# A change to a kernel

A Trainium2 kernel in raw Bass. Each change is traced through the code before it is run; then its result is given, and at the end why.

## The inputs

From the reference program:

~~~python
D_MODEL = 1024
BATCH = 1
SEQ = 512
DEPTH = 2
N_MIXERS = 2
N_NSA_LAYERS = (DEPTH + 1) // 2
N_HGRN_LAYERS = DEPTH // 2
NSA_HEADS = 16
NSA_KV_GROUPS = 4
NSA_GROUP_SIZE = NSA_HEADS // NSA_KV_GROUPS
NSA_HEAD_DIM = D_MODEL // NSA_HEADS
NSA_Q_DIM = NSA_HEADS * NSA_HEAD_DIM
NSA_KV_DIM = NSA_KV_GROUPS * NSA_HEAD_DIM
NSA_IN_DIM = NSA_Q_DIM + 6 * NSA_KV_DIM + 3 * NSA_HEADS
CMP_BLOCK = 32
CMP_STRIDE = 16
SEL_BLOCK = 64
N_SELECT = 8
WINDOW = 512
Q_BLOCK = 32
FORCED_SCORE = 1.0e4
REL_BUCKETS = 32
REL_MAX_DISTANCE = 1024
HGRN_EXPAND = 128
HGRN_HEADS = D_MODEL // HGRN_EXPAND
HGRN_KEY_DIM = HGRN_EXPAND
HGRN_VALUE_DIM = D_MODEL // HGRN_HEADS
HGRN_F_DIM = HGRN_HEADS * HGRN_KEY_DIM
HGRN_IN_DIM = 2 * HGRN_F_DIM + 2 * D_MODEL
HGRN_CHUNK = 32
MOE_GROUPS = 4
MOE_EXPERTS_PER_GROUP = 4
MOE_EXPERTS = MOE_GROUPS * MOE_EXPERTS_PER_GROUP
MOE_TOP_K = 2
MOE_FF = 512
MOE_ROW_BLOCK = 128
NORM_EPS = 1e-6
HEAD_DIM = 64
D_FF = 2752
A_HEADS = 6
A_WIDTH = 384
def setup_inputs(seed=0):
    out = dict(first_inputs(seed))
    for name, value in second_inputs(seed + 1).items():
        if name != "x":
            out[name + "_2"] = value
    return out
def setup_inputs(seed=0):
    import zlib
    import numpy as np
    out = dict(_drawn_inputs(seed))
    spreads = {}
    factors = {'norm_g': 3.33,
     'nsa_q_gain': 8.0,
     'nsa_k_gain': 8.0,
     'nsa_cmp_pe': 6.578,
     'hgrn_lower_bounds': 7.655,
     'hgrn_out_gain': 6.9,
     'ffn1_norm_2': 3.292,
     'rwkv_a0_2': 2.866,
     'rwkv_k_k_2': 8.0,
     'rwkv_k_a_2': 4.81,
     'rwkv_ln_w_2': 5.805,
     'rwkv_ln_b_2': 8.0,
     'rwkv_vres_mu_2': 44.427,
     'rwkv_v0_2': 67.989,
     'dsa_kv_norm_2': 8.0,
     'ffn2_norm_2': 4.671,
     'final_norm_2': 22.117}
    for name, (base, spread) in spreads.items():
        noise = np.random.default_rng([zlib.crc32(name.encode()), seed]).standard_normal(out[name].shape)
        drawn = base * np.exp(spread * noise) if base else spread * noise
        out[name] = jnp.asarray(drawn.astype(out[name].dtype))
    for name, factor in factors.items():
        out[name] = (out[name] * factor).astype(out[name].dtype)
    return out
~~~

## The kernel

This version passes the check below. Parts that the changes do not touch are left out, as marked.

~~~python
from contextlib import ExitStack
from itertools import chain
import numpy as np
import concourse.bass as bass
from concourse import mybir
ALU = mybir.AluOpType
ACT = mybir.ActivationFunctionType
F32 = mybir.dt.float32
F32R = mybir.dt.float32r
I32 = mybir.dt.int32
AX = mybir.AxisListType.X
NEG = -1.0e30
# ... lines 13 to 16 left out
ARENA = 26240
# ... lines 18 to 48 left out
    def mark(self, *key):
        self.n += self.step
        if key:
            self.table[key] = self.n
        return self.sem, self.step
    def also(self, *key):
        self.table[key] = self.n
    def at(self, *key):
        return self.sem, self.table[key] if self.final else 0
# ... lines 58 to 60 left out
    def wait_ge(self, sem, value):
        if value > self.known.get(id(sem), 0):
            self.known[id(sem)] = value
            self.e.wait_ge(sem, value)
# ... lines 65 to 80 left out
    def take(self, key, *ends):
        i = self.n % len(self.bufs)
        self.n += 1
        self.place[key], self.before_it[key], self.ends[i] = i, self.ends[i], ends
        return self.bufs[i]
    def buf(self, key):
        return self.bufs[self.place.get(key, 0)]
    def before(self, key):
        return [signal.at(*event) for signal, *event in self.before_it[key]]
# ... lines 90 to 103 left out
def build(nc, T, out):
    ctx = ExitStack()
    with ctx:
# ... lines 107 to 115 left out
        xT = sb("xT", [128, 8, 512])
        hflat, hflat_r = both("hT", 4096)
        hT, hTr = (x[:, :].rearrange("p (k t) -> p k t", k=8) for x in (hflat, hflat_r))
# ... lines 119 to 134 left out
        sp = Engine(sem("sp_none"))
# ... lines 136 to 162 left out
            def take(self, key, *ends):
                return all_banks.take((self.stage, key), *ends)
            def buf(self, key):
                return all_banks.buf((self.stage, key))
            def before(self, key):
                return all_banks.before((self.stage, key))
# ... lines 169 to 191 left out
        def sm(name, a=0, b=None):
            o, w = SOFF[name]
            return small[:, o + a:o + (w if b is None else b)]
# ... lines 195 to 197 left out
        ident, ones, blk = cn("ident"), cn("ones"), cn("blk")
# ... lines 199 to 201 left out
        rs_row = arena[:, ARENA - 512:ARENA]
# ... lines 203 to 213 left out
        def tiles_job(src, kt=8, n=4):
            return (src, n * kt * 128, [(j * kt * 128 + k * 128, min(4, kt - k) * 128) for j in range(n)
                                        for k in range(0, kt, 4)])
        def halves_job(src, order=(1, 0)):
            return (src, 4096, [(j * 1024 + half * 512, 512) for half in order for j in range(4)])
        def rows_job(src, width):
            return (src, 8 * width, [(k * width, width) for k in range(8)])
        def fetch(s, key, src, cols, *ends):
            buf, arrived = slots.take(key, *ends)
            for end in slots.before(key):
                sp.wait_ge(*end)
# ... lines 225 to 236 left out
        def cut_hi(a, c, i):
            c, i = cut_at(c, i)
            if c is None:
                return
            j, off, w = c.pieces[i]
            src, arrived = slots.buf((c.name, "job", j))
            act.wait_ge(*arrived.at(c.name, "job", j))
            hi, _ = pairs.take((c.name, i), (pe, c.name, "used", i))
            for end in pairs.before((c.name, i)):
                act.wait_ge(*end)
            a.activation(hi[:, 0:w], src[:, off:off + w], ACT.Copy).then_inc(*act.mark(c.name, "hi", i))
        def cut_lo(v, c, i):
            c, i = cut_at(c, i)
            if c is None:
                return
            j, off, w = c.pieces[i]
            src, _ = slots.buf((c.name, "job", j))
            hi, lo = pairs.buf((c.name, i))
            dve.wait_ge(*act.at(c.name, "hi", i))
            v.tensor_tensor(lo[:, 0:w], src[:, off:off + w], hi[:, 0:w].bitcast(F32), ALU.subtract) \
                .then_inc(*dve.mark(c.name, "lo", i))
        def lin3_pe(p, c, ps, pieces, name, count, rh, rl, end, kt=8, ready=None, first=0, stacked=False):
            for i in range(first, first + count):
                bank = ps.take((*name, i), end(i))
                for e in ps.before((*name, i)):
                    pe.wait_ge(*e)
                for k in range(kt):
                    if k % 4 == 0:
                        n = next(pieces)
                        hi, lo = pairs.buf((c.name, n))
                        pe.wait_ge(*dve.at(c.name, "lo", n))
                    if ready is not None:
                        pe.wait_ge(*ready(k))
                    cs = slice(k % 4 * 128, k % 4 * 128 + 128)
                    p.matmul(bank, hi[:, cs], rh[:, k, :], start=k == 0, stop=False, skip_group_check=True)
                    if stacked and k == kt - 1:
                        t = p.matmul(bank, lo[0:64, cs], rh[0:64, k, :], start=False, stop=True, skip_group_check=True)
                    else:
                        p.matmul(bank, hi[:, cs], rl[:, k, :], start=False, stop=False, skip_group_check=True)
                        t = p.matmul(bank, lo[:, cs], rh[:, k, :], start=False, stop=k == kt - 1, skip_group_check=True)
                    if k % 4 == 3 or k == kt - 1:
                        t.then_inc(*pe.mark(c.name, "used", n))
                pe.also(*name, i)
        def two3_pe(p, c, ps, pieces, name, tiles, rh, rl, end, by, ready):
            bank = [ps.take((*name, i), end(i)) for i in tiles]
            n = [[next(pieces) for _ in tiles] for _ in range(2)]
            for j, i in enumerate(tiles):
                for e in ps.before((*name, i)):
                    pe.wait_ge(*e)
            for at in range(0, 8, by):
                for j, i in enumerate(tiles):
                    piece = n[at // 4][j]
                    hi, lo = pairs.buf((c.name, piece))
                    pe.wait_ge(*dve.at(c.name, "lo", piece))
                    for k in range(at, at + by):
                        pe.wait_ge(*ready(k))
                        cs = slice(k % 4 * 128, k % 4 * 128 + 128)
                        p.matmul(bank[j], hi[:, cs], rh[:, k, :], start=k == 0, stop=False, skip_group_check=True)
                        p.matmul(bank[j], hi[:, cs], rl[:, k, :], start=False, stop=False, skip_group_check=True)
                        t = p.matmul(bank[j], lo[:, cs], rh[:, k, :], start=False, stop=k == 7, skip_group_check=True)
                    if k % 4 == 3:
                        t.then_inc(*pe.mark(c.name, "used", piece))
                    if k == 7:
                        pe.also(*name, i)
        def tok3_pe(p, c, ps, pieces, name, width, rh, rl, end, ready=None):
# ... lines 302 to 305 left out
            for k in range(8):
# ... lines 307 to 309 left out
                if ready is not None:
                    pe.wait_ge(*ready(k))
# ... lines 312 to 333 left out
        def rms_act(a, name, ps, m, dst, bias=None, split=False):
            for k in range(8):
                if k > 1:
                    act.wait_ge(*pe.at(name, "ssq", k - 2))
                a.activation(m.sq[k % 2], xT[:, k, :], ACT.Square).then_inc(*act.mark(name, "sq", k))
# ... lines 339 to 349 left out
        def rms_dve(v, name, m, dst, gain, bias=None, lo=None):
# ... lines 351 to 372 left out
            else:
                for k in range(8):
                    v.scalar_tensor_tensor(out=dst[:, k, :], in0=xT[:, k, :], scalar=gain[:, k:k + 1], in1=m.rs,
                                           op0=ALU.mult, op1=ALU.mult).then_inc(*dve.mark(name, "whole", k))
        class Norm(Stage):
            def __init__(self, name, gain, resid):
                self.name, self.gain, self.resid = name, gain, resid
                ar = Arena(AEND - 6144, AEND)
                self.sq, self.acc, self.diag = [ar.f(512), ar.f(512)], ar.f(512), ar.f(4, 128)
                self.lo = ar.r(8, 512)
        def norm_act(a, m, k):
            n = m.name
            act.wait_ge(*m.resid(k))
            if m.gain is not None:
                a.activation(hTr[:, k, :], xT[:, k, :], ACT.Identity, scale=m.gain[:, k:k + 1]) \
                    .then_inc(*act.mark(n, "hi", k))
            if k > 1:
                act.wait_ge(*pool.at(n, "sum", k - 2))
            a.activation(m.sq[k % 2], xT[:, k, :], ACT.Square).then_inc(*act.mark(n, "sq", k))
        def norm_dve(v, m, k):
            n = m.name
            dve.wait_ge(*act.at(n, "hi", k))
# ... lines 395 to 407 stand in the diff
        def norm_col_pe(p, m, ps):
            n = m.name
            bank = ps.take((n, "col"), (act, n, "root"))
            for e in ps.before((n, "col")):
                pe.wait_ge(*e)
            pe.wait_ge(*pool.at(n, "sum", 7))
            for t4 in range(4):
                t = p.matmul(bank[:, t4:t4 + 1], m.acc[:, t4 * 128:t4 * 128 + 128], ones[:, 0:1], start=True, stop=True,
                             skip_group_check=True)
            t.then_inc(*pe.mark(n, "col"))
        def norm_col_act(a, m, ps):
            n = m.name
            act.wait_ge(*pe.at(n, "col"))
            a.activation(rs_root, ps.buf((n, "col"))[:, 0:4], ACT.Sqrt, scale=1.0 / 1024, bias=eps) \
                .then_inc(*act.mark(n, "root"))
        def norm_col_dve(v, m):
# ... lines 424 to 427 left out
            v.tensor_tensor(m.diag, ident.unsqueeze(1).to_broadcast([128, 4, 128]),
                            rs_col.unsqueeze(2).to_broadcast([128, 4, 128]), ALU.mult).then_inc(*dve.mark(n, "diag"))
        def norm_row_pe(p, m, ps):
            n = m.name
            bank = ps.take((n, "row"), (act, n, "row"))
            for e in ps.before((n, "row")):
                pe.wait_ge(*e)
            pe.wait_ge(*dve.at(n, "diag"))
            p.matmul(bank, ones, m.diag.rearrange("p a b -> p (a b)"), start=True, stop=True, skip_group_check=True) \
                .then_inc(*pe.mark(n, "row"))
        def norm_row_act(a, m, ps):
            n = m.name
            act.wait_ge(*pe.at(n, "row"))
            a.activation(rs_row, ps.buf((n, "row")), ACT.Copy).then_inc(*act.mark(n, "row"))
# ... lines 442 to 448 left out
        def group_act(a, key, ps, src, sq, rs, n):
            a.activation(sq, src, ACT.Square).then_inc(*act.mark(*key, "sq"))
            act.wait_ge(*pe.at(*key, "ssq"))
            a.activation(rs, ps.buf((*key, "ssq"))[:, 0:sq.shape[-1]], ACT.Sqrt, scale=1.0 / n, bias=eps) \
                .then_inc(*act.mark(*key, "root"))
        def group_dve(v, key, dst, src, rs, gain):
# ... lines 455 to 457 left out
            if gain is None:
                v.tensor_tensor(dst, src, rs, ALU.mult).then_inc(*dve.mark(*key, "normed"))
            else:
                v.scalar_tensor_tensor(out=dst, in0=src, scalar=gain, in1=rs, op0=ALU.mult, op1=ALU.mult) \
                    .then_inc(*dve.mark(*key, "normed"))
        def factors_pe(p, bank, sq, count, at):
            for i in at:
                for t4 in range(4):
                    o = 2 * (t4 * count + i)
# ... lines 467 to 474 stand in the diff
                bank = ps.take(("ada", j, at), (act, "ada row", j, at))
                for e in ps.before(("ada", j, at)):
                    pe.wait_ge(*e)
                for s, (j, sl) in enumerate(group):
                    src, arrived = slots.buf(("ada", j, sl)) if group in late else pre.slices[sl]
                    w = src.rearrange("p (k c) -> p k c", k=8)
                    pe.wait_ge(*arrived.at("ada", j, sl))
                    pe.wait_ge(*dve.at("cond"))
                    for k in range(8):
                        c = k % 4 * 32
                        t = p.matmul(bank[c:c + 32, :], condz[:, k, 31 - s:63 - s], w[:, k, :], start=k < 4 and s == 0,
                                     stop=k > 3 and s == n - 1, skip_group_check=True)
                    t.then_inc(*pe.mark("ada", j, sl))
                    yield
                    yield
                    if s < n - 1:
                        yield
                bank = ps.take(("ada col", j, at), (dve, "ada", j, at))
                for e in ps.before(("ada col", j, at)):
                    pe.wait_ge(*e)
                pe.wait_ge(*act.at("ada row", j, at))
                for m in range(4):
                    t = p.matmul(bank[:, m:m + 4 * n - 3:4], arow[:, m * 128:m * 128 + 128], which[:, 0:n], start=True,
                                 stop=True, skip_group_check=True)
                t.then_inc(*pe.mark("ada col", j, at))
                yield
        def ada_act(a, ps, groups):
            for group in groups:
                i, (j, at) = adas.index(group), group[0]
                for _ in range(3 * len(group) - 2):
                    yield
                act.wait_ge(*pe.at("ada", *group[-1]))
                if i:
                    act.wait_ge(*pe.at("ada col", *adas[i - 1][0]))
                a.activation(arow, ps.buf(("ada", j, at)), ACT.Copy).then_inc(*act.mark("ada row", j, at))
                yield
                yield
        def ada_dve(v, ps, groups):
            for group in groups:
                n, (j, at) = len(group), group[0]
                for _ in range(3 * n - 1):
                    yield
                dve.wait_ge(*pe.at("ada col", j, at))
                v.tensor_tensor(modv[:, j, at * 4:at * 4 + 4 * n], ps.buf(("ada col", j, at))[:, 0:4 * n],
                                sm("ada_b", j * 24 + at * 4, j * 24 + at * 4 + 4 * n), ALU.add) \
                    .then_inc(*dve.mark("ada", j, at))
                if (j, 3) in group:
                    dve.chain()
                    v.scalar_tensor_tensor(out=Acol[:, j, :], in0=modv[:, j, 8:16], scalar=1.0,
                                           in1=sm("norm_g", 8 * j, 8 * j + 8), op0=ALU.add, op1=ALU.mult) \
                        .then_inc(*dve.mark("ada all", j))
                yield
        pre = Stage("pre")
        ar = Arena()
        Rb = ar.f(16, 512)
        pre.slices = [(arena[:, 4096 + i * SLOT:4096 + (i + 1) * SLOT], weights_in[NSLOT + i]) for i in range(4)]
        ar = Arena(20480)
        pre.sq, pre.rs, pre.tmp = [ar.f(512), ar.f(512)], ar.f(512), [ar.f(512), ar.f(512)]
        arow = arena[:, ARENA - 1152:ARENA - 640]
        pre.rrow, pre.OH, pre.tbl = ar.f(640), ar.f(640), ar.f(16)
        pre.z = arena[:, 0:4096].rearrange("p (k t) -> p k t", k=8)
        pre.ps = Banks("pre")
        pre.cuts = None
        def pre_sp(s, cuts):
            s.dma_start(small[:, 0:EARLY], T["small"][:, 0:EARLY]).then_inc(*consts_in.mark("all"))
            s.dma_start(const[:, :], T["const"]).then_inc(*consts_in.mark("all"))
            s.dma_start(xT[:, :, :], T["x"]).then_inc(*x_in.mark("all"))
            for j, sl in chain(*early):
                dst, arrived = pre.slices[sl]
                s.dma_start(dst, T["ada"][j * 6 + sl]).then_inc(*arrived.mark("ada", j, sl))
            fetch_job(s, cuts, 0)
            fetch_job(s, cuts, 1)
            for dst, src in ((small[:, EARLY:], T["small"][:, EARLY:]), (masks[:, :, :], T["masks"]),
# ... lines 548 to 555 stand in the diff
            for k in range(8):
# ... lines 557 to 563 stand in the diff
            for hf in range(2):
                bank = pre.ps.take(("row", hf), (dve, "pre", "row", hf))
                for e in pre.ps.before(("row", hf)):
                    pe.wait_ge(*e)
                p.matmul(bank[0:16, 0:320], pre.tbl[0:33, :], pre.OH[0:33, hf * 320:hf * 320 + 320], start=True,
                         stop=True, skip_group_check=True).then_inc(*pe.mark("pre", "row", hf))
        def pre_act(a, cuts):
# ... lines 571 to 578 stand in the diff
                    act.wait_ge(*pe.at("pre", "ssq", k - 2))
# ... lines 580 to 594 stand in the diff
            v.memset(qeps, 64e-6).then_inc(*dve.mark())
            v.memset(ceps, -1.0e20).then_inc(*dve.mark("pre", "consts"))
            v.memset(condz, 0.0).then_inc(*dve.mark())
            dve.wait_ge(*consts_in.at("all"))
            v.tensor_reduce(which, ident.rearrange("p (a s) -> p s a", a=4)[:, 0:6, :], AX, ALU.add).then_inc(*dve.mark())
# ... lines 600 to 616 stand in the diff
                    dve.wait_ge(*dve.at("pre", "lo", k - 2))
                v.tensor_scalar(pre.tmp[k % 2], pre.z[:, k, :], Acol[:, 0, k:k + 1], modv[:, 0, k:k + 1], ALU.mult, ALU.add) \
                    .then_inc(*dve.mark("pre", "whole", k))
            def low(k):
                dve.wait_ge(*act.at("pre", "h", k))
# ... lines 622 to 627 stand in the diff
                dve.wait_ge(*pe.at("pre", "row", hf))
                v.tensor_copy(pre.rrow[0:16, hf * 320:hf * 320 + 320], pre.ps.buf(("row", hf))[0:16, 0:320]) \
                    .then_inc(*dve.mark("pre", "row", hf))
        nsa = Stage("nsa")
        ar = Arena()
        ar.at = 8192
        nsa.hl = Arena().r(8, 512)
        nsa.q = ar.f(8, 512)
        nsa.ks, nsa.kw = ar.f(2, 512), ar.f(2, 512)
        nsa.vt = ar.f(4, 512)
        nsa.gate = ar.f(4, 48)
        nsa.kcmp, nsa.vcmp = ar.f(2, 32), ar.f(2, 128)
        nsa.hid = ar.f(4, 32)
        nsa.pev = ar.f(2)
        nsa.qr, nsa.qs, nsa.qneg = ar.f(8, 4, 2), ar.f(8, 4, 2), ar.f(8, 4, 2)
        mark = ar.at
        nsa.kcf, nsa.vcf = ar.f(1056), ar.f(1056)
# ... lines 645 to 651 stand in the diff
            s.dma_start(bass.AP(skew.tensor, 8 * side * 82048, [[82048, 8], [641, 128], [1, 640]]),
                        bass.AP(rdram.tensor, 8 * side * 640, [[640, 8], [0, 128], [1, 640]])).then_inc(*skewed[side].mark("all"))
        def bias_load(s, side):
            sp.wait_ge(*skewed[side].at("all"))
# ... lines 656 to 658 left out
        def nsa_norm(i):
            dst = (nsa.ks if i < 2 else nsa.kw)[:, i % 2, :] if i < 4 else nsa.q[:, i - 4, :]
            return dst, sm("k_gain", 1, 2) if i < 2 else sm("k_gain", 2, 3) if i < 4 else sm("q_gain")
        def nsa_proj_sp(s):
            fetch_job(s, nsa.cuts, 2)
            sp.wait_ge(*dve.at("pre", "row", 1))
# ... lines 665 to 670 left out
            sp.wait_ge(*pe.at("nsa", "raw", 0))
            bias_load(s, 0)
            for side in range(2):
                fetch(s, ("cmp1", side), T["cmp1"][side], SLOT, (pe, "nsa", "cmp1", side))
            sp.wait_ge(*pe.at("nsa", "v"))
            bias_load(s, 1)
        def nsa_proj_pe(p):
            def q_sums(i):
                bank = nsa.ps.take(("q sums", i), (act, "nsa", "q root", i))
                for e in nsa.ps.before(("q sums", i)):
                    pe.wait_ge(*e)
# ... lines 682 to 689 stand in the diff
                        lambda _: (act, "nsa", "norm", i, "sq"))
                if 0 < i < 5:
                    group_pe(p, ("nsa", "norm", i - 1), nsa.ps, blk, nsa.raw[(i - 1) % 2][0])
# ... lines 693 to 695 left out
            lin3_pe(p, nsa.cuts, nsa.ps, pieces, ("nsa", "gates"), 1, hTr, nsa.hl, lambda _: (act, "nsa", "sigmoid"))
# ... lines 697 to 700 left out
            for t4 in range(4):
                t = p.transpose(bank[:, t4 * 48:t4 * 48 + 48], nsa.raw[0][0][0:48, t4 * 128:t4 * 128 + 128],
                                ident[0:48, 0:48])
            t.then_inc(*pe.mark("nsa", "gates turned"))
            tok3_pe(p, nsa.cuts, nsa.ps, pieces, ("nsa", "v"), 512, hTr, nsa.hl, lambda t4: (dve, "nsa", "v", t4))
            for side, buf in enumerate((nsa.kcf, nsa.vcf)):
# ... lines 707 to 712 left out
                pe.wait_ge(*act.at("nsa", "raw", 3))
# ... lines 714 to 720 left out
                pe.wait_ge(*dve.at("nsa", "row", side))
# ... lines 722 to 736 left out
        def nsa_proj_act(a):
            c = nsa.cuts
            for i in range(4):
                cut_hi(a, c, 2 * i + 3)
                cut_hi(a, c, 2 * i + 4)
                act.wait_ge(*pe.at("nsa", "raw", i))
                a.activation((nsa.kc if i < 2 else nsa.vc)[:, i % 2, :], nsa.ps.buf(("nsa", "raw", i)), ACT.Copy) \
                    .then_inc(*act.mark("nsa", "raw", i))
            def squares(i):
# ... lines 746 to 749 left out
                else:
                    a.activation(nsa_norm(i)[0], bank, ACT.Identity, scale=nsa_norm(i)[1]).then_inc(*act.mark())
# ... lines 752 to 798 left out
        def nsa_proj_dve(v):
            c = nsa.cuts
            dve.wait_ge(*inputs_in.at("all"))
            for buf, of in ((nsa.kcf, "pe_k"), (nsa.vcf, "pe_v")):
                v.tensor_copy(buf[:, 1024:1056], sm(of)).then_inc(*dve.mark())
# ... lines 804 to 807 left out
            def norm(i):
                dst, gain = nsa_norm(i)
# ... lines 810 to 824 left out
                v.tensor_copy(nsa.vt[:, t4, :], nsa.ps.buf(("nsa", "v", t4))).then_inc(*dve.mark("nsa", "v", t4))
            for side in range(2):
# ... lines 827 to 829 left out
                v.tensor_copy(nsa.raw[0][0][0:65, 0:128], nsa.ps.buf(("cmp1", side))[0:65, 0:128]) \
                    .then_inc(*dve.mark("nsa", "row", side))
# ... lines 832 to 844 left out
            v.tensor_scalar(z, y, -1.0, None, ALU.mult).then_inc(*dve.mark("nsa", "q factor"))
        ar.at = mark
# ... lines 847 to 852 left out
        att.ps = banks(0, 1, 2, 3, 4, 5)
        att.ada = banks(6)
        att.out = banks(7)
        att.lo = arena_r[:, 8192:12288].rearrange("p (k t) -> p k t", k=8)
# ... lines 857 to 927 left out
        def att_act(a, cuts):
# ... lines 929 to 952 left out
            def values(u):
                tile, b, qt = att.units[u]
                if b == 2 and qt == 3:
                    act.wait_ge(*pe.at("att", "values", u))
                    a.activation(hTr[:, tile, :], att.out.buf(tile), ACT.Copy).then_inc(*act.mark("att", "o hi", tile))
# ... lines 958 to 967 left out
        def att_dve(v, cuts):
# ... lines 969 to 1008 left out
            def scale(u):
# ... lines 1010 to 1054 left out
                pool.wait_ge(*act.at("nsa", "q root", tile + 4))
# ... lines 1056 to 1067 left out
        def res_pe(p, m, moe):
            pe.also("edge", m.name)
            pieces = iter(range(16))
            for i in range(8):
                lin3_pe(p, m.cuts, m.ps, pieces, (m.name, "out"), 1, m.hi, m.lo, lambda i: (dve, m.name, "out", i), first=i,
                        ready=(lambda k: dve.at("att", "o lo", k)) if i == 0 else None)
# ... lines 1074 to 1088 left out
        def res_dve(v, m, gate, moe):
            edge(dve, m.name)
            route_early_dve(v, moe)
            for i in range(8):
# ... lines 1093 to 1095 left out
                v.scalar_tensor_tensor(out=xT[:, i, :], in0=m.ps.buf((m.name, "out", i)), scalar=gate[:, i:i + 1],
                                       in1=xT[:, i, :], op0=ALU.mult, op1=ALU.add).then_inc(*dve.mark(m.name, "out", i))
# ... lines 1098 to 1397 left out
            g.tensor_tensor(m.acc, m.sq[0], m.sq[1], ALU.add).then_inc(*pool.mark(n, "sum", 0))
# ... lines 1399 to 1402 left out
                g.tensor_tensor(m.acc, m.acc, m.sq[k % 2], ALU.add).then_inc(*pool.mark(n, "sum", k))
        def moe_act(a, m, norm=None, cuts=None):
# ... lines 1405 to 1418 left out
            for t4 in range(1, 4):
                for hf in range(2):
                    act.wait_ge(*pe.at(n, "row", t4, hf))
                    a.activation(m.rows[:, t4, hf * 512:hf * 512 + 512], m.rps.buf((t4, hf)), ACT.Copy,
                                 scale=m.rs[:, t4:t4 + 1]).then_inc(*act.mark(n, "row", t4, hf))
# ... lines 1424 to 1498 left out
        def moe_dve(v, m, norm=None, cuts=None):
# ... lines 1500 to 1702 left out
        hg.hl = Arena(ARENA - 4096).r(8, 512)
        hg.root, hg.rs = tiny[:, 44:48], tiny[:, 48:52]
# ... lines 1705 to 1708 left out
        hg.raw = Arena(2560).f(1024)
# ... lines 1710 to 1714 left out
        hg.after, hg.diag1 = hg.places[:, 0:128], hg.places[:, 288:320]
# ... lines 1716 to 1722 left out
        hg.AT, hg.ke, hg.sq, hg.St = ar.f(512), ar.f(384), ar.f(512), [ar.f(128) for _ in range(3)]
        hg.X = [hflat[:, i * 2048:i * 2048 + 2048] for i in range(2)]
        hg.cuts = Cuts("hgrn", [rows_job(T["hgrn"][i], 512) for i in range(4)]
                       + [tiles_job(T["hgrn"][4 + i]) for i in range(4)])
        hg.ps = Banks("hgrn")
# ... lines 1728 to 1732 left out
        hg.cuts.next = hg.out
# ... lines 1734 to 1798 left out
        def hg_proj_pe(p):
# ... lines 1800 to 1808 left out
            pieces = iter(range(len(hg.cuts.pieces)))
            def ready(k):
                return dve.at("hgrn", "x lo", k)
            tok3_pe(p, hg.cuts, hg.ps, pieces, ("hgrn", "f", 0), 512, hTr, hg.hl, lambda t4: (act, "hgrn", "f", 0, t4),
                    ready=ready)
# ... lines 1814 to 1936 left out
        def hg_scan_pe(p):
# ... lines 1938 to 1968 left out
            def near(h):
# ... lines 1970 to 1973 left out
                blocks(bank, 0, hg.kx[h % 2], hg.q[:, h, :]).then_inc(*pe.mark("hgrn", "diag", h))
# ... lines 1975 to 2100 left out
        def hg_scan_act(a):
# ... lines 2102 to 2106 left out
            def turned(h):
                act.wait_ge(*pe.at("hgrn", "k", h))
                if h > 1:
                    act.wait_ge(*dve.at("hgrn", "weighted", h - 2, 6))
                    act.wait_ge(*pe.at("hgrn", "diag", h - 2))
# ... lines 2112 to 2208 left out
        def hg_scan_dve(v):
# ... lines 2210 to 2316 left out
            for s, (t, half) in enumerate(hg.parts):
                if s > 3:
                    cut_lo(v, c, s + 3)
                if half:
                    dve.wait_ge(*pe.at("hgrn", "out", t))
                    v.scalar_tensor_tensor(out=xT[:, t, :], in0=hg.outs.buf(t), scalar=modv[:, 2, 16 + t:17 + t],
                                           in1=xT[:, t, :], op0=ALU.mult, op1=ALU.add).then_inc(*dve.mark("hgrn", "out", t))
        def hg_pool(g):
# ... lines 2325 to 2329 left out
            def qe(h):
                pool.wait_ge(*dve.at("hgrn", "weighted", h, 6))
                pool.wait_ge(*pe.at("hgrn", "diag", h))
# ... lines 2333 to 2363 left out
        def ffn_pe(p, m):
            n, nm = m.name, m.norm
            pieces = iter(range(len(m.cuts.pieces)))
# ... lines 2367 to 2375 left out
            for part, kt in enumerate(m.kt):
                if part:
                    lin3_pe(p, m.cuts, m.ps, pieces, (n, "gu", part), m.gu[part], hTr, nm.lo, emptied(part))
                lin3_pe(p, m.cuts, m.ps, pieces, (n, "down", part), 8, m.gh, m.gl, lambda i: (dve, n, "down", part, i), kt,
                        ready=lambda k: dve.at(n, "g lo", part, k), stacked=part == 2)
        def ffn_act(a, m, then):
# ... lines 2382 to 2402 left out
            for part, kt in enumerate(m.kt):
                for i in range(m.gu[part]):
                    cut_hi(a, c, next(ahead))
                    cut_hi(a, c, next(ahead))
# ... lines 2407 to 2414 left out
                        gate_up(0, 2)
                for i in range(8):
                    cut_hi(a, c, next(ahead))
# ... lines 2418 to 2423 stand in the diff
            def last_half():
                low, high = slice(0, 64), slice(64, 128)
                sg, su, bank = m.sg[1], m.su[1], m.ps.buf((n, "gu", 2, 10))
                dve.wait_ge(*pe.at(n, "gu", 2, 10))
                dve.chain()
                v.tensor_tensor(sg[low], bank[low], rs_row[low], ALU.mult).then_inc(*dve.mark(n, "gate", 2, 5))
                v.tensor_tensor(su[low], bank[high], rs_row[high], ALU.mult).then_inc(*dve.mark(n, "up", 2, 5))
# ... lines 2431 to 2436 left out
            def gate_up(part, i):
# ... lines 2438 to 2443 left out
                if i % 2 == 0:
                    dve.chain()
                    v.tensor_tensor(sg, bank, rs_row, ALU.mult).then_inc(*dve.mark(n, "gate", part, f))
                else:
                    dve.chain()
                    v.tensor_tensor(su, bank, rs_row, ALU.mult).then_inc(*dve.mark(n, "up", part, f))
# ... lines 2450 to 2455 left out
            for part, kt in enumerate(m.kt):
                for i in range(m.gu[part]):
# ... lines 2458 to 2463 left out
                    elif i == 2:
                        dve.wait_ge(*act.at(m.norm.name, "row"))
# ... lines 2466 to 2481 left out
        def mix_plan(l):
# ... lines 2483 to 2526 left out
            early, late = slot_bufs[1], slot_bufs[0]
# ... lines 2528 to 2599 left out
        def mix_proj_sp(s, m):
            fetch_jobs(s, m.cuts)
            sp.wait_ge(*pe.at(m.name, "index", 3, 7))
            s.dma_start(m.rot, T["rot"]).then_inc(*rot_in.mark(m.name))
            for eng in (pe, act, dve):
                sp.wait_ge(*eng.at("edge", m.name + " shift"))
            s.dma_start(m.decay, T["ret"]).then_inc(*decay_in.mark(m.name))
        def mix_proj_pe(p, m):
            n, nm = m.name, m.norm
            pieces = iter(range(len(m.cuts.pieces)))
# ... lines 2610 to 2647 left out
        def mix_proj_act(a, m):
            n, c = m.name, m.cuts
            side = index_act(a, m)
            for s in range(len(m.order) + 2):
                first, second = mix_cuts(m, s)
                for i in first:
                    cut_hi(a, c, i)
                if 0 < s <= len(m.order):
                    i = m.order[s - 1]
                    if i is None:
                        for t4 in range(4):
                            act.wait_ge(*pe.at(n, "tok"))
                            a.activation(m.rv[:, t4, :], m.ps.buf((n, "tok", t4))[:, 0:256], ACT.Identity,
                                         scale=rs_col[:, t4:t4 + 1]).then_inc(*act.mark(n, "tok", t4))
# ... lines 2662 to 2687 left out
                if s > 1:
# ... lines 2689 to 2692 left out
                    elif i is not None and i not in range(10, 25):
# ... lines 2694 to 2696 left out
                        a.activation(o[rows], x[rows], ACT.Identity, scale=keep[rows]).then_inc(*act.mark(n, "kept", i))
# ... lines 2698 to 2700 left out
        def mix_proj_dve(v, m):
            n, c = m.name, m.cuts
            side = index_dve(v, m)
            def scaled(i):
                if i is None:
                    for t4 in range(4):
                        dve.wait_ge(*act.at(n, "tok", t4))
                        col = rs_col[:, t4:t4 + 1]
# ... lines 2709 to 2723 left out
                else:
                    v.tensor_tensor(m.dsts[i], bank, rs_row, ALU.mult).then_inc(*dve.mark(n, "proj", i))
# ... lines 2726 to 2732 left out
            for s in range(len(m.order) + 3):
                first, second = mix_cuts(m, s)
                for i in first:
                    cut_lo(v, c, i)
                if s == 3:
                    dve.wait_ge(*act.at(m.norm.name, "row"))
# ... lines 2739 to 2749 left out
                if s == 1:
# ... lines 2751 to 2753 left out
                    v.tensor_scalar(m.omu[:, 10:11], sm("vmu"), -1.0, 1.0, ALU.mult, ALU.add).then_inc(*dve.mark(n, "kept"))
# ... lines 2755 to 2907 left out
        def index_act(a, m):
            n = m.name
            u = 0
            for qt in range(1, 4):
                w = (qt + 1) * 128
                for h in range(8):
# ... lines 2914 to 2918 left out
                    a.activation(m.rel[u % 2][:, 0:w], m.ps.buf(("index", qt, h))[:, 0:w], ACT.Relu,
                                 scale=0.125 * 8 ** -0.5).then_inc(*act.mark(n, "relu", qt, h))
# ... lines 2921 to 3060 left out
        def dsa_dve(v, m):
# ... lines 3062 to 3074 left out
            def scale(u):
# ... lines 3076 to 3088 left out
            def take(key, *end):
                bank = ps.take(key, *end)
                for e in ps.before(key):
                    pe.wait_ge(*e)
                return bank
# ... lines 3094 to 3268 left out
        def head_pe(p, m, i):
# ... lines 3270 to 3272 left out
            def take(what, end):
                bank = [m.cps.take((what, i, r), end(r)) for r in range(2)]
                for r in range(2):
                    for e in m.cps.before((what, i, r)):
                        pe.wait_ge(*e)
                return bank
# ... lines 3279 to 3299 left out
            for k in range(1, 6):
                bank = take(("TX", k), lambda r: ((dve if r else act), n, "TX", i, k))
                pe.wait_ge(*dve.at(n, "T", i, k - 1))
# ... lines 3303 to 3361 left out
        def head_dve(v, m, i):
# ... lines 3363 to 3370 left out
            def update(what, k, *key):
                dve.wait_ge(*pe.at(n, *key))
                for hh in range(2):
                    v.copy_predicated(TT[:, hh], each(masks[:, k, 0:64], 4), quarter(ps.buf((what, i, hh)))) \
                        .then_inc(*dve.mark(n, "T", i, k))
# ... lines 3376 to 3401 left out
            def take(key, *end):
                bank = ps.take(key, *end)
                for e in ps.before(key):
                    pe.wait_ge(*e)
                return bank
# ... lines 3407 to 3581 left out
        def mix_out_dve(v, m):
# ... lines 3583 to 3617 left out
            for s in range(4, 16):
# ... lines 3619 to 3621 left out
                if ks[0] == 3:
# ... lines 3623 to 3625 left out
                    v.tensor_tensor(xT[:, i, :], m.ps.buf(("out", i)), xT[:, i, :], ALU.add).then_inc(*dve.mark(c.name, "out", i))
# ... lines 3627 to 3659 left out
        def mix_out_sp(s, m, c):
            for j, name in enumerate((" chunks", " rwkv norm")):
                for eng in (pe, act, dve):
                    sp.wait_ge(*eng.at("edge", m.name + name))
                fetch_job(s, c, j)
        fin = Stage("fin")
        fin.o = Arena(8192).f(8, 512)
# ... lines 3667 to 3686 stand in the diff
        moes = [moe_plan(0, lambda k: dve.at("nsa out", "out", k)), moe_plan(1, lambda k: dve.at("hgrn", "out", k))]
        ffns = [[ffn_plan(0, 0, "f1n", lambda k: dve.at("moe1", "out", k)),
                 ffn_plan(0, 1, "f2n", lambda k: dve.at("mix0 out", "out", k))],
# ... lines 3690 to 3692 left out
        afters = [[mixes[0].norm, ffns[1][0].norm], [mixes[1].norm, fin.norm]]
# ... lines 3694 to 3697 left out
        def sync_program(s):
            pre_sp(s, nsa.cuts)
            nsa_proj_sp(s)
            for j, sl in chain(*late):
                fetch(s, ("ada", j, sl), T["ada"][j * 6 + sl], SLOT, (pe, "ada", j, sl))
# ... lines 3703 to 3742 left out
        def vector_program(v):
# ... lines 3744 to 3751 left out
            for l in range(2):
                ffn_dve(v, ffns[l][0], afters[l][0])
                m = mixes[l]
                mix_dve(v, m)
                ffn_dve(v, ffns[l][1], afters[l][1])
            fin_dve(v)
        def pool_program(g):
# ... lines 3759 to 3762 left out
            route_pool(g, moes[1])
            moe_pool(g, moes[1])
            norm_pool(g, ffns[0][0].norm)
# ... lines 3766 to 3772 stand in the diff
            own.start(Count())
            program(own.e)
# ... lines 3775 to 3780 left out
        def _(e):
            sp.start(e)
# ... lines 3783 to 3882 left out
    out["nsa"] = np.concatenate([_tiles(w[:, cols], 4),
                                 _rows(np.concatenate([w[:, 1792:2048], w[:, 2304:2560]], axis=1)),
                                 _tiles(_pad(w[:, 2560:2608], 512), 4)], axis=0)
# ... lines 3886 to 3957 left out
def kernel(**inputs):
# ... lines 3959 to 3963 left out
    T = {k[3:]: nc.dram_tensor(k, v.shape, mybir.dt.from_np(v.dtype), kind="ExternalInput").ap()
# ... lines 3965 to 3970 left out
~~~

## The check

Each version is built for the chip and then run in the instruction-level simulator with its race detector on. The run must end, and the outputs must be finite and agree with the reference within bounds. A version can fail by a data race, a semaphore race, a deadlock, NaN or inf, wrong values, a read of memory that it has not written, or a refusal by the build. The simulator fills memory that was never written with NaN and refuses most reads of bytes that still belong to an earlier tile.

## Change 1, to the kernel above

~~~diff
--- before.py
+++ after.py
@@ -395,13 +395,13 @@
             v.scalar_tensor_tensor(out=m.lo[:, k, :], in0=xT[:, k, :], scalar=m.gain[:, k:k + 1],
                                    in1=hTr[:, k, :].bitcast(F32), op0=ALU.mult, op1=ALU.subtract) \
                 .then_inc(*dve.mark(n, "lo", k))
-        def norm_pool(g, m):
+        def norm_pool(g, m, n_sums=8):
             n = m.name
             pool.wait_ge(*act.at(n, "sq", 0))
             pool.wait_ge(*act.at(n, "sq", 1))
             g.tensor_tensor(m.acc, m.sq[0], m.sq[1], ALU.add).then_inc(*pool.mark(n, "sum", 0))
             pool.also(n, "sum", 1)
-            for k in range(2, 8):
+            for k in range(2, n_sums):
                 pool.wait_ge(*act.at(n, "sq", k))
                 pool.chain()
                 g.tensor_tensor(m.acc, m.acc, m.sq[k % 2], ALU.add).then_inc(*pool.mark(n, "sum", k))
@@ -467,8 +467,8 @@
                     t = p.matmul(bank[:, o:o + 2], sq(i)[:, t4 * 128:t4 * 128 + 128], blk[:, 0:128:64], start=True, stop=True,
                                  skip_group_check=True)
             return t
-        adas = [[(0, sl)] for sl in range(4)] + [[(0, 4), (0, 5)]] + [[(j, sl) for sl in range(6)] for j in range(1, 4)]
-        early, late = adas[0:4], adas[4:]
+        adas = [[(0, sl) for sl in range(4)], [(0, 4), (0, 5)]] + [[(j, sl) for sl in range(6)] for j in range(1, 4)]
+        early, late = adas[0:1], adas[1:]
         def ada_pe(p, ps, groups):
             for group in groups:
                 n, (j, at) = len(group), group[0]
@@ -548,8 +548,6 @@
                              (pre.OH[0:33, :], T["onehot"]), (pre.tbl[0:33, :], T["tbl"])):
                 s.dma_start(dst, src).then_inc(*inputs_in.mark("all"))
         def pre_pe(p):
-            for _ in ada_pe(p, pre.ps, early[0:1]):
-                pass
             bank = pre.ps.take("ssq", (act, "pre", "root"))
             for e in pre.ps.before("ssq"):
                 pe.wait_ge(*e)
@@ -557,7 +555,7 @@
                 pe.wait_ge(*act.at("pre", "sq", k))
                 p.matmul(bank, ones, pre.sq[k % 2], start=k == 0, stop=k == 7, skip_group_check=True) \
                     .then_inc(*pe.mark("pre", "ssq", k))
-            for _ in ada_pe(p, pre.ps, early[1:]):
+            for _ in ada_pe(p, pre.ps, early):
                 pass
         def pre_row_pe(p):
             pe.wait_ge(*inputs_in.at("all"))
@@ -571,8 +569,6 @@
             act.wait_ge(*consts_in.at("all"))
             act.wait_ge(*dve.at("pre", "consts"))
             a.activation(cond, sm("c"), ACT.Silu).then_inc(*act.mark("cond"))
-            for _ in ada_act(a, pre.ps, early[0:1]):
-                pass
             act.wait_ge(*x_in.at("all"))
             for k in range(8):
                 if k > 1:
@@ -580,15 +576,15 @@
                 a.activation(pre.sq[k % 2], xT[:, k, :], ACT.Square).then_inc(*act.mark("pre", "sq", k))
             act.wait_ge(*pe.at("pre", "ssq", 7))
             a.activation(pre.rs, pre.ps.buf("ssq"), ACT.Sqrt, scale=1.0 / 1024, bias=eps).then_inc(*act.mark("pre", "root"))
-            for _ in ada_act(a, pre.ps, early[1:]):
+            for _ in ada_act(a, pre.ps, early):
                 pass
-            for i in range(3):
-                cut_hi(a, cuts, i)
             act.wait_ge(*dve.at("ada all", 0))
             for k in range(8):
                 act.wait_ge(*dve.at("pre", "z", k))
                 a.activation(hTr[:, k, :], pre.z[:, k, :], ACT.Identity, scale=Acol[:, 0, k:k + 1], bias=modv[:, 0, k:k + 1]) \
                     .then_inc(*act.mark("pre", "h", k))
+                if k < 3:
+                    cut_hi(a, cuts, k)
         def pre_dve(v, cuts, lo):
             v.memset(eps, 1e-6).then_inc(*dve.mark())
             v.memset(geps, 64e-5).then_inc(*dve.mark())
@@ -600,17 +596,13 @@
             dve.chain()
             dve.wait_ge(*act.at("cond"))
             v.tensor_copy(condz[:, :, 31], cond).then_inc(*dve.mark("cond"))
-            for _ in ada_dve(v, pre.ps, early[0:1]):
-                pass
             dve.wait_ge(*act.at("pre", "root"))
             v.reciprocal(pre.rs, pre.rs).then_inc(*dve.mark())
             dve.chain()
             for k in range(8):
                 v.tensor_tensor(pre.z[:, k, :], xT[:, k, :], pre.rs, ALU.mult).then_inc(*dve.mark("pre", "z", k))
-            for _ in ada_dve(v, pre.ps, early[1:]):
+            for _ in ada_dve(v, pre.ps, early):
                 pass
-            for i in range(3):
-                cut_lo(v, cuts, i)
             dve.chain()
             def whole(k):
                 if k > 1:
@@ -622,6 +614,8 @@
                 dve.wait_ge(*dve.at("pre", "whole", k))
                 v.tensor_tensor(lo[:, k, :], pre.tmp[k % 2], hTr[:, k, :].bitcast(F32), ALU.subtract) \
                     .then_inc(*dve.mark("pre", "lo", k))
+                if k < 3:
+                    cut_lo(v, cuts, k)
             pipeline(8, whole, low)
         def pre_row_dve(v):
             for hf in range(2):
@@ -645,7 +639,7 @@
         nsa.kc, nsa.vc = (x[:, 0:1024].rearrange("p (a b) -> p a b", a=2) for x in (nsa.kcf, nsa.vcf))
         nsa.raw = [[ar.f(512), ar.f(512)] for _ in range(2)]
         nsa.cuts = Cuts("nsa", [tiles_job(T["nsa"][i]) for i in range(4)]
-                        + [tiles_job(T["nsa"][5][:, 0:1024], n=1), rows_job(T["nsa"][4], 512)])
+                        + [tiles_job(T["nsa"][5][:, 0:1024], n=1), rows_job(T["nsa"][4], 512)], two=True)
         nsa.ps = Banks("nsa")
         def bias_skew(s, side):
             sp.wait_ge(*bias_row_out.at("all"))
@@ -682,8 +676,9 @@
                 pe.wait_ge(*act.at("nsa", "norm", i, "sq"))
                 factors_pe(p, bank, lambda _: nsa.raw[i % 2][0], 1, (0,)).then_inc(*pe.mark("nsa", "q sums", i))
             pieces = iter(range(len(nsa.cuts.pieces)))
-            lin3_pe(p, nsa.cuts, nsa.ps, pieces, ("nsa", "raw"), 4, hTr, nsa.hl, lambda i: (act, "nsa", "raw", i),
-                    ready=lambda k: dve.at("pre", "lo", k))
+            two3_pe(p, nsa.cuts, nsa.ps, pieces, ("nsa", "raw"), (0, 1), hTr, nsa.hl, lambda i: (act, "nsa", "raw", i), 1,
+                    lambda k: dve.at("pre", "lo", k))
+            lin3_pe(p, nsa.cuts, nsa.ps, pieces, ("nsa", "raw"), 2, hTr, nsa.hl, lambda i: (act, "nsa", "raw", i), first=2)
             pre_row_pe(p)
             for i in range(12):
                 lin3_pe(p, nsa.cuts, nsa.ps, pieces, ("nsa", "proj", i), 1, hTr, nsa.hl,
@@ -2418,6 +2413,8 @@
                     cut_hi(a, c, next(ahead))
                     if part == 2:
                         norm_act(a, then, i)
+                        if then is fin.norm:
+                            fin_gain(a, i)
         def ffn_dve(v, m, then):
             n, c = m.name, m.cuts
             ahead = iter(range(3, 6 + len(c.pieces)))
@@ -3667,20 +3664,46 @@
         fin.norm = Norm("fin norm", None, lambda k: dve.at("ffn11", "down", 2, k))
         fin.ps = Banks("fin")
         def fin_pe(p):
-            norm_col_pe(p, fin.norm, fin.ps)
-            norm_row_pe(p, fin.norm, fin.ps)
+            m, n = fin.norm, fin.norm.name
+            bank = fin.ps.take((n, "col"), (act, n, "root"))
+            for e in fin.ps.before((n, "col")):
+                pe.wait_ge(*e)
+            pe.wait_ge(*pool.at(n, "sum", 6))
+            for t4 in range(4):
+                p.matmul(bank[:, t4:t4 + 1], m.acc[:, t4 * 128:t4 * 128 + 128], ones[:, 0:1], start=t4 == 0, stop=False,
+                         skip_group_check=True)
+            pe.wait_ge(*act.at(n, "sq", 7))
+            for t4 in range(4):
+                t = p.matmul(bank[:, t4:t4 + 1], m.sq[1][:, t4 * 128:t4 * 128 + 128], ones[:, 0:1], start=False, stop=True,
+                             skip_group_check=True)
+            t.then_inc(*pe.mark(n, "col"))
+            bank = fin.ps.take((n, "wide"), (dve, "fin", 5))
+            for e in fin.ps.before((n, "wide")):
+                pe.wait_ge(*e)
+            pe.wait_ge(*dve.at(n, "diag"))
+            p.matmul(bank, ones, m.diag.rearrange("p a b -> p (a b)"), start=True, stop=True, skip_group_check=True) \
+                .then_inc(*pe.mark(n, "wide"))
+            norm_row_pe(p, m, fin.ps)
+        def fin_gain(a, k):
+            a.activation(fin.o[:, k, :], xT[:, k, :], ACT.Copy, scale=sm("finn")[:, k:k + 1]).then_inc(*act.mark("fin", "gain", k))
         def fin_act(a):
             norm_col_act(a, fin.norm, fin.ps)
             norm_row_act(a, fin.norm, fin.ps)
         def fin_dve(v):
             norm_col_dve(v, fin.norm)
-            dve.wait_ge(*act.at("fin norm", "row"))
-            for k in range(8):
-                v.scalar_tensor_tensor(out=fin.o[:, k, :], in0=xT[:, k, :], scalar=sm("finn")[:, k:k + 1], in1=rs_row,
-                                       op0=ALU.mult, op1=ALU.mult).then_inc(*dve.mark("fin", k))
+            dve.wait_ge(*pe.at("fin norm", "wide"))
+            for k in range(6):
+                dve.wait_ge(*act.at("fin", "gain", k))
+                v.tensor_tensor(fin.o[:, k, :], fin.o[:, k, :], fin.ps.buf(("fin norm", "wide")), ALU.mult) \
+                    .then_inc(*dve.mark("fin", k))
+        def fin_pool(g):
+            pool.wait_ge(*act.at("fin norm", "row"))
+            for k in (6, 7):
+                pool.wait_ge(*act.at("fin", "gain", k))
+                g.tensor_tensor(fin.o[:, k, :], fin.o[:, k, :], rs_row, ALU.mult).then_inc(*pool.mark("fin", k))
         def fin_sp(s):
-            for k in range(8):
-                sp.wait_ge(*dve.at("fin", k))
+            for k in (0, 1, 2, 6, 3, 4, 7, 5):
+                sp.wait_ge(*(pool if k > 5 else dve).at("fin", k))
                 s.dma_start(out[:, k, :], fin.o[:, k, :]).then_inc(*result_out.mark("all"))
             sp.wait_ge(*result_out.at("all"))
         nsa_res = res_plan("nsa out", [T["nsa_out"][i] for i in range(2)], banks(0, 1, 2, 5, 6, 7))
@@ -3766,7 +3789,8 @@
             for l in range(2):
                 norm_pool(g, mixes[l].norm)
                 norm_pool(g, ffns[l][1].norm)
-                norm_pool(g, afters[l][1])
+                norm_pool(g, afters[l][1], 7 if l else 8)
+            fin_pool(g)
         programs = [(sync_program, sp), (tensor_program, pe), (scalar_program, act), (vector_program, dve),
                     (pool_program, pool)]
         for program, own in programs:
~~~

### Trace

1. Hunks in order.
- `norm_pool` gains `n_sums`. It touches `m.acc`, `m.sq` and the pool "sum" events.
- `adas`: four single groups become one group of four, with `early` = `adas[0:1]`. It touches `arow`, `modv[:, 0, 0:16]` and the "ada" banks.
- `pre_pe`, `pre_act`, `pre_dve`: the first ada group no longer precedes the sums of squares. `cut_hi`/`cut_lo` 0..2 move into the h and lo loops.
- `nsa.cuts` gets `two=True`, and raw tiles 0 and 1 go through `two3_pe` with `by`=1.
- `ffn_act` calls `fin_gain`, writing `fin.o` early.
- `fin_pe`, `fin_dve`, the new `fin_pool` and `fin_sp` split the column sum, add bank "wide", and share the products between DVE and Pool.
- `pool_program` passes 7 for l=1 and calls `fin_pool`.

2. Ada group of four, n=4. Slices s=0..3 use `condz[:, k, 31 - s:63 - s]`. Column 31 holds cond, so it lands in row s of each quadrant. `start=k < 4 and s == 0` starts each of the four quadrants once, and later matmuls add. The other rows add zeros, because `condz` was memset. The column step writes `bank[:, m:m + 13:4]`, four columns per m, with m=0..3 filling columns 0..15. Starts at m=1..3 clear bits only; nothing accumulates there, so the data stays. DVE reads `[:, 0:16]` and writes `modv[:, 0, 0:16]`.

3. Is `Acol` for j=0 still made? `(0, 3) in group` is true. `dve.chain()` separates it from the `modv` write, and "ada all" 0 is marked once. The late group i=1 waits `pe.at("ada col", *adas[0][0])`, which is ("ada col", 0, 0) and exists. Events ("ada", 0, 1..3) at group level vanish. No printed line reads them as group events; `pe.mark("ada", j, sl)` remains per slice.

4. Waits lost with the removed first group. PE used to meet `dve.at("cond")` before reading `ones`. Now its first matmul waits `act.at("pre", "sq", 0)`, and ACT has already waited `consts_in`, "pre consts" and `x_in`. DVE reaches `xT` after `act.at("pre", "root")`, which follows the same `x_in` wait. `ada_pe` still waits `dve.at("cond")` itself, and DVE marks that before its wait on root. No cycle arises: the root needs only ACT squares and PE sums.

5. Moved cuts. ACT issues h0, hi0, h1, hi1, h2, hi2, h3..h7. Each hi needs job 0 arrived and a free pair; three pairs were already taken before any use in the old order. DVE `low(k)` waits h k, then `cut_lo` waits hi k, which directly follows. No ACT instruction in this loop waits on a lo, because z and "ada all" are complete by then. `lo` is `nsa.hl` at words 0..4096, the same words as `pre.z`. Slice k is overwritten after `act.at("pre", "h", k)` and after the "whole" k wait, so both readers are closed.

6. `two3_pe`, tiles (0, 1), `by`=1. n = [[0, 1], [2, 3]]. At at=0, piece 0 serves tile 0 and piece 1 serves tile 1, each waiting `dve.at("pre", "lo", 0)`. At at=3, used 0 and used 1 are marked. At at=4, pieces 2 and 3 are needed. Could ACT be stuck? With four pairs, hi 3 takes the last free pair and hi 4 waits used 0, which comes at at=3 and needs only cuts 0 and 1 and lo 3. ACT waits for raw 0 only after hi 4. At at=7, used 2 and raw 0 share an increment, then used 3 and raw 1. Next hi 5 and hi 6 wait used 1 and 2, already reached. `lin3_pe` with first=2 then takes pieces 4..7, and hi 8 waits used 4, which needs only piece 4.

7. Does the data match? `tiles_job` orders tile 0 halves, then tile 1 halves, so the piece list must swap entries 1 and 2. That is the job of `two=True`. The body of `Cuts` is left out, as is whether it touches only the first four entries. The helper and flag cannot be judged beyond this; printed lines show no mismatch.

8. Does early ACT writing of `nsa.kcf` hit `pre.slices` (4096..20480)? PE raw follows PE's ada reads in order, and `modv` values used in h follow the ada column. The DVE write of `buf[:, 1024:1056]` follows its wait on `pe.at("ada col", 0, 0)`. Both are ordered.

9. Final column sum. Pool with `n_sums`=7 does k=2..6, so acc holds squares 0..6. PE waits sum 6 and writes columns 0..3 with `start=t4 == 0`. Would columns 1..3 add stale data? The Trainium skill's PSUM page states that a first matmul clears the bits of the whole 2 KiB bank across the quadrants written. The output spans 128 partitions, so columns 1..3 overwrite. After `act.at(n, "sq", 7)` the four matmuls on `sq[1]` find bits set and add. The sum has eight terms.

10. `sq[1]` lifetime: ACT writes k=7 after `pool.at(n, "sum", 5)`, the last Pool read of it. Nothing rewrites it. Is sum 7 awaited? `norm_act` asks only up to sum 5, and `fin_pe` no longer calls `norm_col_pe`.

11. "wide" and "row" are consecutive takes, so they are different banks. DVE reads "wide" while PE fills and ACT reads "row"; no shared bank. "wide" ends at ("fin", 5), which DVE marks. `tensor_tensor` has one PSUM input. Pool reads only `fin.o` and `rs_row` in SBUF, after `act.at("fin norm", "row")` and gain 6, 7. `fin_sp` waits Pool for 6 and 7 and DVE for 0..5, each tile once.

12. `fin_gain(a, i)` runs in `ffn_act` part 2 after `norm_act` waited on `dve.at("ffn11", "down", 2, i)`, so `xT[:, i, :]` is final. Copy with a per-partition scale is already used for `m.rows`. `fin` is bound before programs run. The gain times 1/rms product is algebraically unchanged.

13. The destination is `Arena(8192).f(8, 512)`, words 8192..12287, now written while PE still reads `m.gh` and `m.gl` for down tiles i+1..7. Gate and up scratch is finished, since down 0 of part 2 already needed every "g lo". `gh` and `gl` at eight tiles each take 8192 words, which would fit below 8192, but `ffn_plan` is left out. The fin norm scratch lies in the top 6144 words of the norm area. No printed overlap exists.

14. The bank rotation shifts by six takes in pre; ends are recorded per bank. The fixed-bank stages' handover is left out.

15. Nothing printed fails. The riskiest access is `fin_gain` writing `fin.o` under live `gh`/`gl` reads, where an overlap would be a race; the closing placement at 8192 is only partly visible. Second is the piece order under `two=True`. The partial start in the column sum is closed by bank-wide clearing. The forecast is a pass.

Verdict before the run: it passes the check (chance of passing: 77 in 100).

### Result

The version passed the check. It also gave the right result on a Trainium2 chip.

## Why change 1 passed

A near version failed with a data race:

~~~text
PsumBankConflict: PSUM bank conflict (core 0): Activation READ(ps5) and the earlier DVE READ(ps5) both use PSUM bank 5, partitions 0-31, and nothing orders them: the earlier instruction is DVE instruction #4200 and engine Activation is only synchronized with DVE instructions through #4194.
Prior Instruction I-38412 : DVE TensorTensor out=[dt.float32@arena_set+10752:[[26240, 128], [1, 512]]] in=[dt.float32@arena_set+10752:[[26240, 128], [1, 512]], dt.float32@ps5_set:[[512, 128], [1, 512]]] op=AluOpType.mult  update:S[dve_done]++1
[cut]
~~~

From that version to this one:

~~~diff
--- before.py
+++ after.py
@@ -3678,4 +3678,10 @@
                              skip_group_check=True)
             t.then_inc(*pe.mark(n, "col"))
+            bank = fin.ps.take((n, "wide"), (dve, "fin", 5))
+            for e in fin.ps.before((n, "wide")):
+                pe.wait_ge(*e)
+            pe.wait_ge(*dve.at(n, "diag"))
+            p.matmul(bank, ones, m.diag.rearrange("p a b -> p (a b)"), start=True, stop=True, skip_group_check=True) \
+                .then_inc(*pe.mark(n, "wide"))
             norm_row_pe(p, m, fin.ps)
         def fin_gain(a, k):
@@ -3686,8 +3692,8 @@
         def fin_dve(v):
             norm_col_dve(v, fin.norm)
-            dve.wait_ge(*pe.at("fin norm", "row"))
+            dve.wait_ge(*pe.at("fin norm", "wide"))
             for k in range(6):
                 dve.wait_ge(*act.at("fin", "gain", k))
-                v.tensor_tensor(fin.o[:, k, :], fin.o[:, k, :], fin.ps.buf(("fin norm", "row")), ALU.mult) \
+                v.tensor_tensor(fin.o[:, k, :], fin.o[:, k, :], fin.ps.buf(("fin norm", "wide")), ALU.mult) \
                     .then_inc(*dve.mark("fin", k))
         def fin_pool(g):
~~~

The easiest place to break is the final scaling, where DVE multiplies straight from PSUM while ACT copies the same broadcast out to `rs_row`. DVE now waits `pe.at("fin norm", "wide")` and reads `fin.ps.buf(("fin norm", "wide"))`, while `norm_row_act` reads its own "row" bank. The two takes are consecutive and `take` uses `i = self.n % len(self.bufs)`, so the banks differ.

The near version had DVE wait for and read "row". Its message names DVE instruction #4200, writing at 10752. Since (10752 - 8192) / 512 = 5, this is the product for k=5, the last of six. ACT was ordered only through #4194, six instructions earlier, likely the `m.diag` product. The ACT instruction is not printed; it is likely the Copy in `norm_row_act`.

The rule is in both the message and the Trainium skill's PSUM page: two engines may not touch one bank and quadrant at once, read against read included. The extra matmul buys the separation.

The split column sum also holds. Only t4=0 starts, and by that page a start clears the whole bank's bits over the written quadrants. Columns 1 to 3 therefore overwrite first, and the `sq[1]` matmuls add afterwards.

The trace in hindsight. The forecast was right. Step 11 decided it: "wide" and "row" are separate takes, so DVE and ACT share no bank. Step 9 closed the partial start with the right rule.



Step 6 assumes four pairs, and step 7 assumes what `two=True` does in the unprinted `Cuts`. Step 13 guesses the size and place of `gh` and `gl`, and step 14 leaves the fixed-bank handover open. For the simulator the pass shows this much: the piece order gave right values, and no race or deadlock was reported. The correct chip run supports the values there as well.

To carry over. When a PSUM result gains a second reader on another engine, check that the two reads are ordered or lie in different banks, because two reads of one bank and quadrant conflict as well.
